# A change to a kernel

A Trainium2 kernel in raw Bass. Each change is traced through the code before it is run; then its result is given, and at the end why.

## The inputs

From the reference program:

~~~python
D_MODEL = 1024
BATCH = 1
SEQ = 1024
DEPTH = 1
D_MIX = D_MODEL
ATTN_HEADS = 8
ATTN_KV_HEADS = 2
ATTN_HEAD_DIM = 64
ATTN_GROUP = ATTN_HEADS // ATTN_KV_HEADS
WINDOW = 128
BLOCK = 128
N_BUCKETS = 32
MAX_DISTANCE = 128
GDN_HEADS = 4
GDN_HEAD_DIM = 128
CONV_K = 5
CHUNK = 64
N_DIR = 2
D_FF = 4 * D_MODEL
EPS = 1e-6
ATTN_Q = ATTN_HEADS * ATTN_HEAD_DIM
ATTN_KV = ATTN_KV_HEADS * ATTN_HEAD_DIM
GDN_W = GDN_HEADS * GDN_HEAD_DIM
D_IN = ATTN_Q + 2 * ATTN_KV + 4 * GDN_W + 2 * N_DIR * GDN_HEADS
SPLIT_POINTS = (ATTN_Q,
                ATTN_Q + ATTN_KV,
                ATTN_Q + 2 * ATTN_KV,
                ATTN_Q + 2 * ATTN_KV + 3 * GDN_W,
                ATTN_Q + 2 * ATTN_KV + 4 * GDN_W,
                ATTN_Q + 2 * ATTN_KV + 4 * GDN_W + N_DIR * GDN_HEADS)
N_BRANCH = 3
BRANCH_WIDTH = D_MODEL // 2
POOL_WINDOWS = (2, 4, 8, 16)
N_POOL_GROUPS = len(POOL_WINDOWS)
POOL_GROUP = BRANCH_WIDTH // N_POOL_GROUPS
CONV_K_2 = 3
SB_HEAD_DIM = 64
def setup_inputs(seed=0):
    out = dict(first_inputs(seed))
    for name, value in second_inputs(seed + 1).items():
        if name != "x":
            out[name + "_2"] = value
    return out
def setup_inputs(seed=0):
    import zlib
    import numpy as np
    out = dict(_drawn_inputs(seed))
    spreads = {}
    factors = {'norm_mix_w': 2.724,
     'attn_sink': 64.0,
     'gdn_norm_w': 4.465,
     'conv_b_2': 8.0,
     'norm_ffn_w': 8.0}
    for name, (base, spread) in spreads.items():
        noise = np.random.default_rng([zlib.crc32(name.encode()), seed]).standard_normal(out[name].shape)
        drawn = base * np.exp(spread * noise) if base else spread * noise
        out[name] = __import__('jax').numpy.asarray(drawn.astype(out[name].dtype))
    for name, factor in factors.items():
        out[name] = (out[name] * factor).astype(out[name].dtype)
    return out
~~~

## The kernel

This version passes the check below. Parts that the changes do not touch are left out, as marked.

~~~python
import math
from collections import namedtuple
from contextlib import ExitStack
import numpy as np
import concourse.bass as bass
from concourse import mybir
F32 = mybir.dt.float32
F32R = mybir.dt.float32r
ALU = mybir.AluOpType
ACT = mybir.ActivationFunctionType
S = 1024
NEG = -1.0e30
# ... lines 13 to 26 left out
PAIR_TURNS = [(i, t) for t in (0, 2) for i in range(EARLY)] + [(0, 6), (1, 6)]
PAIR_TURNS += [(g + i, t) for g in (0, 2) for t in ((1, 3, 4, 5, 6) if g else (1, 3, 4, 5)) for i in range(2)]
PAIR_TURNS += [(i, t) for i in range(EARLY, 16) for t in range(7)]
def pair_banks():
    turn = {x: n for n, x in enumerate(PAIR_TURNS)}
    free, bank, was = [(n - 6, n, None) for n in range(6)], [], []
    for n, (i, t) in enumerate(PAIR_TURNS):
# ... lines 34 to 38 left out
        free.append(((turn[i, 4] if t == 6 and turn[i, 4] > n else n) + 1, got[1], n))
# ... lines 40 to 48 left out
class Waits:
    def __init__(self, e):
        self.e, self.seen = e, {}
    def wait_ge(self, *events):
        most = {}
        for sem, value in events:
            most[sem.name] = sem, max(value, most.get(sem.name, (sem, 0))[1])
        for sem, value in most.values():
            if self.seen.get(sem.name, 0) < value:
                self.seen[sem.name] = value
                self.e.wait_ge(sem, value)
class Rehearsal:
    def __init__(self):
        self.after, self.ns, self.table = [], 0.0, None
    def wait_ge(self, *events):
        self.after += events
# ... lines 65 to 78 left out
    def activation(self, out, in_, f, **kw):
        self.ns += 165 + 0.87 * width(out) + 93 * sum(not isinstance(x, (int, float)) for k, x in kw.items())
        self.table = TABLE_OF.get(f, self.table)
# ... lines 82 to 106 left out
class Plan:
# ... lines 108 to 111 left out
        self.rings, self.slot, self.before = {}, {}, {}
    def ring(self, name, n):
        self.rings[name] = n
    def add(self, engine, name, *key, rank=5, ring=None, frees=None, behind=()):
        self.steps.append((engine, name, key, rank, ring, frees, behind))
# ... lines 117 to 119 left out
    def done(self, name, *key):
        if self.value is None:
            return name, key
        return self.sems[self.group(name, key)], self.value[name, key]
    def part(self, name, key, n):
        if self.value is None:
            return name, key
        return self.sems[self.group(name, key)], self.value[name, key] - self.parts[name] + n
    def tick(self, name, *key):
        if self.value is None:
            return None, 1
        return self.sems[self.group(name, key)], 16 if self.engine[name] == "sp" else 1
    def bank(self, name, *key):
        return self.slot.get((name, key), 0)
    def freed(self, name, *key):
        if self.value is None or (name, key) not in self.before:
# ... lines 136 to 139 left out
        for engine, name, key, rank, ring, frees, behind in self.steps:
# ... lines 141 to 144 left out
    def settle(self, programs):
        info = self.rehearse(programs)
        seq = {k: n for n, k in enumerate(info)}
        after, next_of, left = {}, {}, {}
# ... lines 149 to 166 left out
        def start(q, k):
            t = max(clock[q], when[k])
            ring = info[k][4]
            if ring is not None and len(taken[ring]) >= self.rings[ring]:
# ... lines 171 to 177 left out
        for _ in range(len(info)):
            best = None
            for q, ks in ready.items():
                pick = None
                for k in ks:
                    t = start(q, k)
                    c = (max(t, clock[q] + 40), info[k][3], seq[k], k)
                    if pick is None or c < pick:
                        pick = c
                if pick and pick[0] < math.inf and (best is None or pick[0] < best[0]):
                    best = (pick[0], q, pick[3])
            assert best is not None, ("no step can start", {q: ks[:8] for q, ks in ready.items()})
# ... lines 190 to 193 left out
            if q == "act" and r.table is not None:
# ... lines 195 to 200 left out
            if ring is not None:
# ... lines 202 to 206 left out
            for x in after.get(k, ()):
                when[x] = max(when.get(x, 0.0), ends[k])
            for x in (*after.get(k, ()), *next_of.get(k, ())):
# ... lines 210 to 217 left out
        for q, ks in order.items():
            for name, key in ks:
                g = self.group(name, key)
                count[g] = count.get(g, 0) + (self.parts.get(name, 1) * (16 if q == "sp" else 1))
# ... lines 222 to 224 left out
class Memory:
    def __init__(self, nc, A, ctx):
        names = [0]
        def at(kb, shape, dt=F32):
            names[0] += 1
            return nc.alloc_sbuf_tensor_at(f"t{names[0]}", shape, dt, offset=BASE + int(kb * KB))
        def many(kb, step, n, shape, dt=F32):
            return [at(kb + step * i, shape, dt) for i in range(n)]
        def scratch(name, shape):
            return nc.dram_tensor(name, shape, F32, kind="Internal").ap()
        self.A = A
        self.banks = [ctx.enter_context(nc.psum_tensor(f"bank{i}", [128, 512], F32)) for i in range(8)]
        half = [128, 512]
        assert A["cst"].shape[1] * 4 <= 8.25 * KB
        self.cst = at(0, [128, A["cst"].shape[1]])
        self.raw = many(12, 4, 2, [128, 8, 128])
        self.whi = many(20, 4, 3, [128, 8, 128], F32R)
        self.wlo = many(32, 4, 3, [128, 8, 128], F32R)
        self.XH, self.XL = at(44, [128, 8, S], F32R), at(76, [128, 8, S], F32R)
        self.xin = at(108, [128, 8, S])
        self.sqr1, self.acc1, self.rb1 = many(140, 2, 3, half), many(146, 2, 2, half), many(196.5, 2, 2, half)
        self.kF, self.qF = at(108, [128, 4, S]), at(124, [128, 4, S])
        self.kT, self.vT = at(140, [128, 8, 512]), at(156, [128, 8, 512])
        self.kaF, self.vaT = at(172, [128, S]), at(176, [128, 8, 128])
        self.raws = many(180, 4.125, 2, [128, S + 4])
        self.tmp = many(188.5, 4, 2, [128, S])
        self.sqt, self.abF = at(200.5, [128, S]), at(176, [16, S])
        self.rows, self.gT = at(11, [128, 64]), at(9, [128, 128])
        self.gu, self.gw = at(205, [128, 8, 8]), at(205.25, [128, 8, 8])
        self.small = at(205.5, [128, 9, 64])
        self.G = {n: self.small[:, i, :].rearrange("p (n j) -> p n j", j=8) for i, n in enumerate(("g", "beta", "ngc", "kds", "egl"))}
        self.hb, self.oh, self.bv = at(11.5, [33, 8]), at(172, [33, 512]), at(174, [8, 512])
        self.kkst, self.kkS, self.Z = many(182, 2, 3, [128, 4, 128]), at(180, [128, 2, 16, 16]), at(180, [128, 2, 2, 16, 2, 16])
        self.L, self.outer, self.gS = at(200.5, [128, 2, 2, 16, 16]), at(9.5, [128, 256]), at(204.5, [128, 2, 2, 2, 16])
        self.C16 = [at(o, [128, 4, 2, 16]) for o in (204, 204.5, 205, 8.25)]
        self.kk_scr, self.inv_scr = scratch("kk_scr", [8, 128, 512]), scratch("inv_scr", [2, 8, 32, 512])
        self.qa_scr, self.z_scr = scratch("qa_scr", [4, 128, S]), scratch("z_scr", [4, 128, S])
        self.gT_scr, self.bias_scr = scratch("gT_scr", [128, 128]), scratch("bias_scr", [8, 512])
        self.U = []
        for kb in (12, 48):
            u = {n: many(kb + 2 * i, 16, 2, [128, 4, 128]) for i, n in enumerate(("EB", "D", "AT", "TT", "QK", "kd", "qd", "kE"))}
            u["T"], u["P"] = u["D"], u["EB"]
            u["S"], u["r"] = at(kb + 32, [128, 4, 128]), at(kb + 34, [128, 4, 128])
            self.U.append(u)
        self.bias, self.prob = many(84, 6, 2, [128, 4, 384]), many(96, 6, 2, [128, 4, 384])
        self.oF, self.pT = at(180, [128, 4, S]), many(196, 2, 2, half)
        self.qaB, self.ao = at(200, [128, 4, 128]), at(202, [128, 4, 128])
        self.sm, self.sqg = at(11.25, [128, 2, 64]), at(9, [128, 4, 128])
        self.attn_scr = scratch("attn_scr", [4, 128, S])
        self.H = at(108, [128, 8, S])
        self.yA, self.yG = many(140, 2, 4, half), many(148, 2, 4, half)
        self.acc, self.rb, self.sc = many(188, 2, 2, half), many(192, 2, 2, half), many(197, 2, 2, half)
        self.sqr3 = self.sqr4 = many(201, 2, 3, half)
# ... lines 278 to 284 stand in the diff
        self.hid_first = [{6: self.sc[0], 0: self.sc[1]}, {6: at(220, half), 0: self.acc[0]}, {6: self.sqr3[0], 0: self.sqr3[1]}, {6: self.acc[1], 0: self.sqr3[2]}]
        row = [128, 4, 128]
        self.R1 = [at(44 + 32 * l + 4 * k, row) for k0 in (0, 4) for l in range(2) for k in range(k0, k0 + 4)]
        self.R2 = [at(46 + 32 * l + 4 * k, row) for l in range(2) for k in range(8)]
        self.R3 = many(140, 2, 16, row)
        self.wrow = many(12, 2, 2, row)
        self.xrow = [at(o, half) for o in (16, 18, 220)]
        self.xs = [(at(o, half, F32R), at(o + 2, half, F32R)) for o in (208, 212, 192, 216)]
        self.q1, self.u2 = many(172, 2, 4, half), many(180, 2, 4, half)
        self.u3 = self.q1
        self.pairs = [dict(q=at(145 + 12 * i, [128, S]), k=at(149 + 12 * i, [128, S]), v=at(153 + 12 * i, [128, 8, 128])) for i in range(2)]
        self.e2, self.m2, self.w2 = (many(o, 4, 2, [128, S]) for o in (169, 177, 185))
        self.wT, self.yS = many(193, 2, 2, half), [at(201, [128, S]), at(120, [128, S])]
        self.plw, self.stage = at(205.5, [128, 4, 128]), many(108, 4, 3, [128, S])
        self.w16, self.pool_t = many(124, 4.0625, 2, [128, S + 16]), many(132.25, 4, 3, [128, S])
        self.mask = [at(9, [128, 128], F32R), at(9.5, [128, 128], F32R)]
        self.y_scr, self.g_scr = scratch("y_scr", [3, 4, 128, S]), scratch("g_scr", [36, 128, S])
        self.BH, self.BL = at(145, [128, 12, 512], F32R), at(169, [128, 12, 512], F32R)
        self.ld = many(132.25, 2, 6, half)
        self.MH, self.ML, self.OF = at(44, [128, 8, 512], F32R), at(60, [128, 8, 512], F32R), at(76, [128, 8, 512])
        self.gl, self.mg, self.xr = many(92, 2, 6, half), many(104, 2, 2, half), at(108, [128, 8, 512])
        self.sqr5, self.acc5, self.rb5 = many(193, 2, 3, half), many(199, 2, 2, half), many(203, 2, 2, half)
    def C(self, name, a=0, b=None):
        o, n = self.A["cst_at"][name]
        return self.cst[:, o + a:o + (n if b is None else b)]
    def x(self, x):
        if x[0] in ("X1", "Y", "X2", "X3"):
            return self.XH, self.XL
        return {"B": (self.BH, self.BL), "M": (self.MH, self.ML)}[x[0]]
    def weight(self, n):
        i, a = (1 + n % 6 // 2) % 3, 4 * (n % 2)
        return self.whi[i][:, a:a + 4, :], self.wlo[i][:, a:a + 4, :]
    def pair_operand(self, t, k):
        if t in (0, 2):
            return [x[:, k + 2 * t, 0:512] for x in (self.XH, self.XL)]
        if t in (3, 6):
            return [x[:, k + (4 if t == 6 else 0), 512:1024] for x in (self.XH, self.XL)]
        return [x[:, k, :] for x in self.T[{1: 2, 4: 1, 5: 4}[t]]]
    def hid_tile(self, i, t):
        return (self.hid_first[i] if i < EARLY and t in (0, 6) else self.hid[i % 2])[t]
    def pair_raw(self, i, r):
        return self.raw[r] if i % 2 else self.rawE[r]
    def row_of(self, first):
        return bass.AP(tensor=self.gT_scr.tensor, offset=first * 128, ap=[[0, 128], [1, 512]])
HALF = [slice(0, 512), slice(512, 1024)]
def x_events(x, kt, half):
    if x[0] == "X1":
        return ("x1h", half, kt), ("x1l", half, kt)
    if x[0] == "Y":
        return (("yah", half, kt), ("yal", half, kt)) if kt < 4 else (("zh", half, kt - 4), ("zlo", half, kt - 4))
    if x[0] == "X3":
# ... lines 336 to 359 left out
class Bulk:
    def __init__(self):
        self.jobs, self.at, self.stage = [], {}, {}
        tile = 0
        def put(stage, tile, w0, nk, x, x0, half, kind, arg, nbanks, early=()):
            n = len(self.jobs) - self.stage.setdefault(stage, len(self.jobs))
            self.at[kind, arg, half] = len(self.jobs)
            bank = early[n] if n < len(early) else (n - len(early)) % nbanks
# ... lines 368 to 396 left out
def tensor_engine(e, q, K):
    M, B, p = K.mem, K.bulk, K.plan
    C, banks, done, part, tick = M.C, M.banks, p.done, p.part, p.tick
    ident, ones = C("ident"), C("ones")
    def products(b, i):
        j = B.jobs[b]
        ps, hi, lo = banks[j.bank], M.whi[K.at3(j.tile)], M.wlo[K.at3(j.tile)]
        XH, XL = M.x(j.x)
        hs = slice(0, 512) if j.x[0] in ("B", "M") else HALF[j.half]
        if i == 0:
            q.wait_ge(*[done(*x) for x in K.bank_free(b)])
            q.wait_ge(done("whi", j.tile))
        for k in range(*j.parts[i]):
# ... lines 410 to 413 left out
            q.wait_ge(done("wlo", j.tile))
# ... lines 415 to 562 left out
    def fsum(h):
        q.wait_ge(done("hac", 3, h, 7), *[done(*x) for x in K.p2_end])
# ... lines 565 to 573 left out
    def fa(i, t):
        n, ps = K.turn[i, t], banks[K.pair_bank[K.turn[i, t]]]
        q.wait_ge(*[done(*x) for x in K.pair_bank_free(i, t)])
        hi, lo = M.weight(n)
        for k in range(4):
            high, low = pair_events(t, k)
            last = three(ps[:, :], (hi[:, k, :], lo[:, k, :]), M.pair_operand(t, k), ([done("vh", n), done(*high)], [done("vl", n)], [done(*low)]),
                         k == 0, k == 3)
        last.then_inc(*tick("fa", i, t))
    def fb(t, k):
# ... lines 584 to 587 left out
        for m in range(4):
            ps = banks[OUT_BANKS[t % 2][m]]
            last = three(ps[:, :], (hi[:, m, :], lo[:, m, :]), [y[:, :] for y in M.xs[x % 4]],
                         ([done("vh", n), done("xh", t, k)], [done("vl", n)], [done("xlo", t, k)]), k == 0, k == 15)
# ... lines 592 to 650 left out
def scalar_engine(e, q, K):
    M, B, p = K.mem, K.bulk, K.plan
    C, banks, done, part, tick, G = M.C, M.banks, p.done, p.part, p.tick, M.G
# ... lines 654 to 662 left out
    def whi(n):
        q.wait_ge(done("wload", n), *[done(*x) for x in K.weight_slot(n)])
        nk = M.A["w_tiles"][n][1]
        copy(M.whi[K.at3(n)][:, 0:nk, :], M.raw[K.at2(n)][:, 0:nk, :]).then_inc(*tick("whi", n))
    def vh(n):
        src, after = K.weight_source(n)
        q.wait_ge(done(*after), *[done(*x) for x in K.pair_slot(n)])
        copy(M.weight(n)[0], src).then_inc(*tick("vh", n))
# ... lines 671 to 807 left out
    def zh(h, j):
        q.wait_ge(done("zm", h, j), *[done(*x) for x in K.p2_end])
        copy(M.XH[:, 4 + j, HALF[h]], M.yG[j][:, :]).then_inc(*tick("zh", h, j))
    def hsq(st, h, m):
        o = K.sum_order(st, h, m)
        if st == 3:
            q.wait_ge(done("evd", B.at["h", (3, m), h]), *[done(*x) for x in K.p2_end])
# ... lines 815 to 841 left out
    def fe(i):
        q.wait_ge(done("fa", i, 0), *[done(*x) for x in K.tile_freed(i, 6)])
        copy(M.hid_tile(i, 6)[:, :], banks[K.pair_bank[K.turn[i, 0]]][:, :]).then_inc(*tick("fe", i))
# ... lines 845 to 914 left out
    return {"whi": whi, "sq1": sq1, "nr": nr, "x1h": x1h, "ev": ev, "btc": btc, "cw": cw, "silu": silu, "sqk": sqk, "kr": kr, "ktc": ktc, "vtc": vtc,
            "vatc": vatc, "vsilu": vsilu, "gb": gb, "ge": ge, "gf": gf, "kkc": kkc, "lex": lex, "ebx": ebx, "ltt": ltt, "cn": cn, "gsq": gsq, "gq": gq, "zs": zs, "gr": gr, "ae": ae,
            "atc": atc, "yah": yah, "zh": zh, "hsq": hsq, "hsq2": hsq2, "fr": fr, "x2h": x2h, "th": th, "fe": fe, "fsq": fsq, "xh": xh, "f1": f1, "vh": vh, "na": na, "nc": nc, "x3h": x3h, "mask": mask,
            "vc": vc, "se": se, "sx": sx, "stc": stc, "bs": bs, "bh": bh, "gsig": gsig, "mh": mh, "osq": osq, "or": orr}
def vector_engine(e, q, K):
    M, B, p = K.mem, K.bulk, K.plan
    C, banks, done, part, tick, G = M.C, M.banks, p.done, p.part, p.tick, M.G
# ... lines 922 to 947 left out
    def cv(m):
        raw, y = M.raws[m % 2], M.tmp[m % 2]
        dst = y[:, :] if m >= 8 else (M.kF if m < 4 else M.qF)[:, m % 4, :]
        q.wait_ge(done("cw", m))
        for j in range(1, 5):
# ... lines 953 to 955 left out
            stt(y[:, :] if j < 4 else dst, raw[:, j:j + S], w, y[:, :], ALU.mult, ALU.add).then_inc(*tick("cv", m))
# ... lines 957 to 1101 left out
    def zm(h, j):
        z = M.yG[j][:, :]
        q.wait_ge(done("zl", h, j), *[done("gn", *K.norm_of(n)) for n in range(4 * h, 4 * h + 4)])
        tt(z, M.oF[:, j, HALF[h]], z, ALU.mult).then_inc(*tick("zm", h, j))
    def gg():
        q.wait_ge(done("c0"), *[done(*x) for x in K.p2_end])
# ... lines 1108 to 1156 left out
            tt(y, y, ps[:, :], ALU.mult).then_inc(*tick("evd", b))
        elif j.kind in ("pg", "cg", "sg", "mg", "sv"):
            n = B.stg[j.kind, j.arg]
            q.wait_ge(done("nc", h), *[done(*x) for x in K.stage_freed(n)])
            tt(M.stage[n % 3][:, c], ps[:, :], M.sc[h][:, :], ALU.mult).then_inc(*tick("evd", b))
        else:
            n = 24 * h + 3 * j.arg + int(j.kind[1])
            g = M.gl[n % 6]
            out = g
            q.wait_ge(done("gsig", n))
            if j.kind == "b0":
                out = M.mg[j.arg % 2]
                q.wait_ge(*[done(*x) for x in K.merge_freed(h, j.arg)])
            tt(out[:, :], g[:, :], ps[:, :], ALU.mult).then_inc(*tick("evd", b))
    def hac(st, h, m):
        o = K.sum_order(st, h, m)
        q.wait_ge(done("hsq", st, h, m))
        if m:
            q.wait_ge(done("hac", st, h, m - 1))
        else:
            q.wait_ge(*[done(*x) for x in K.p2_end])
        add_square(("hac", st, h, m), h, m, M.acc[h], M.sqr3[o % 3], m == 0)
    def hac2(h, m):
        was = K.sum_before(h, m)
        q.wait_ge(done("hsq2", h, m))
        if was is not None:
            q.wait_ge(done("hac2", h, was))
        else:
            q.wait_ge(done("hst", 0, 5))
        add_square(("hac2", h, m), h, m, M.sc[h], M.sqr4[(K.sum_order(4, h, m) + 1) % 3], was is None)
    def xn(h, kt):
        x = M.H[:, kt, HALF[h]]
        q.wait_ge(done("fr", h), done("ho", kt // 2, h), done("hsq", 3, h, kt))
        stt(x, x, C("g_ffn", kt, kt + 1), M.rb[h][:, :], ALU.mult, ALU.mult).then_inc(*tick("xn", h, kt))
    def x2l(h, kt):
        q.wait_ge(done("x2h", h, kt), done("xn", h, kt))
        low(M.XL[:, kt, HALF[h]], M.H[:, kt, HALF[h]], M.XH[:, kt, HALF[h]]).then_inc(*tick("x2l", h, kt))
    def tx(c, k):
        def x(m, h):
            return M.H[:, m, HALF[h]]
        if c == 3:
            q.wait_ge(done("xn", 1, k), done("xn", 1, k + 4))
            tt(x(k, 1), x(k + 4, 1), x(k, 1), ALU.subtract).then_inc(*tick("tx", c, k))
        elif c == 2:
            q.wait_ge(done("tx", 3, k), done("x2h", 0, k), done("x2l", 0, k), done("xn", 0, k))
            tt(x(k, 0), x(k, 1), x(k, 0), ALU.add).then_inc(*tick("tx", c, k))
        else:
            h = 1 if c == 1 else 0
            q.wait_ge(done("tx", 2, k), done("x2h", h, k + 4), done("x2l", h, k + 4))
            tt(x(k + 4, h), x(k + 4, h), x(k, 0), ALU.subtract).then_inc(*tick("tx", c, k))
    def tl(c, k):
# ... lines 1208 to 1215 stand in the diff
        a, b = slice(0, 4), slice(4, 8)
        q.wait_ge(done("wpair", i, 0), done("wpair", i, 1))
        if c == 3:
            tt(r1[:, a, :], r0[:, a, :], r1[:, a, :], ALU.subtract).then_inc(*tick("ws", i, c))
        elif c == 2:
            q.wait_ge(done("ws", i, 3))
            if i >= 2:
                q.wait_ge(*[done(x, K.turn[i - 2, 1]) for x in ("vh", "vl")])
            tt(s2, r1[:, b, :], r1[:, a, :], ALU.subtract).then_inc(*tick("ws", i, c))
        else:
            q.wait_ge(done("ws", i, 2))
            if i >= EARLY:
                q.wait_ge(*[done(x, K.turn[i, 0 if c == 1 else 2]) for x in ("vh", "vl")])
            if c == 1:
                tt(r0[:, a, :], s2, r0[:, a, :], ALU.add).then_inc(*tick("ws", i, c))
            else:
                tt(r0[:, b, :], r0[:, b, :], s2, ALU.subtract).then_inc(*tick("ws", i, c))
    def pair_bank(i, t):
        return banks[K.pair_bank[K.turn[i, t]]][:, :]
    def fu2(i):
        q.wait_ge(done("fa", i, 1), done("fe", i), *[done(*x) for x in K.tile_freed(i, 3)])
        tt(M.hid_tile(i, 3)[:, :], M.hid_tile(i, 6)[:, :], pair_bank(i, 1), ALU.add).then_inc(*tick("fu2", i))
    def fc11(i):
        q.wait_ge(done("fa", i, 2), done("fe", i), *[done(*x) for x in K.tile_freed(i, 0)])
        tt(M.hid_tile(i, 0)[:, :], M.hid_tile(i, 6)[:, :], pair_bank(i, 2), ALU.add).then_inc(*tick("fc11", i))
    def fu3(i):
        q.wait_ge(done("fa", i, 3), done("fu2", i), *[done(*x) for x in K.tile_freed(i, 2)])
        tt(M.hid_tile(i, 2)[:, :], M.hid_tile(i, 3)[:, :], pair_bank(i, 3), ALU.add).then_inc(*tick("fu3", i))
    def fc22(i):
        q.wait_ge(done("fa", i, 4), done("fu3", i), done("fu2", i), done("fc11", i))
        tt(M.hid_tile(i, 6)[:, :], M.hid_tile(i, 2)[:, :], pair_bank(i, 4), ALU.add).then_inc(*tick("fc22", i))
    def fu4(i):
        x = M.hid_tile(i, 3)[:, :]
        q.wait_ge(done("fa", i, 4), done("fu3", i))
        tt(x, x, pair_bank(i, 4), ALU.add).then_inc(*tick("fu4", i))
    def fc21(i):
        x = M.hid_tile(i, 2)[:, :]
        q.wait_ge(done("fa", i, 5), done("fc22", i))
        tt(x, x, pair_bank(i, 5), ALU.add).then_inc(*tick("fc21", i))
    def fc12(i):
        x = M.hid_tile(i, 3)[:, :]
        q.wait_ge(done("fa", i, 6), done("fu4", i))
        tt(x, x, pair_bank(i, 6), ALU.add).then_inc(*tick("fc12", i))
    def ft3(i):
        x = M.hid_tile(i, 3)[:, :]
        q.wait_ge(done("fsq", i, 6), done("fsq", i, 3))
        tt(x, M.hid_tile(i, 6)[:, :], x, ALU.subtract).then_inc(*tick("ft3", i))
    def ft2(i):
        q.wait_ge(done("ft3", i), done("fsq", i, 0), *[done(*x) for x in K.tile_freed(i, 1)])
        tt(M.hid_tile(i, 1)[:, :], M.hid_tile(i, 3)[:, :], M.hid_tile(i, 0)[:, :], ALU.add).then_inc(*tick("ft2", i))
# ... lines 1266 to 1269 left out
    def wc(t, k):
# ... lines 1271 to 1276 left out
        else:
            q.wait_ge(done("wc", 1, k), done("wb", 2, k), *[done(x, 112 + 16 * y + k) for x in ("vh", "vl") for y in range(2)])
# ... lines 1279 to 1407 left out
    return dict(pads=pads, nacc=nacc, x1l=x1l, cv=cv, kn=kn, ga=ga, gc=gc, gd=gd, lmul=lmul, zi=zi, sol=sol, zt=zt, dd=dd, a1=a1, a2=a2, qkm=qkm, lp=lp, lt=lt, cr=cr, cO=cO, cs=cs,
                gn=gn, am=am, as1=as1, as2=as2, ao=ao, yal=yal, zm=zm, gg=gg, evd=evd, hac=hac, hac2=hac2, x2l=x2l, xn=xn, tx=tx, tl=tl, ws=ws, fu2=fu2, fu3=fu3, fc11=fc11, fu4=fu4, fc22=fc22, fc21=fc21, fc12=fc12, ft3=ft3, ft2=ft2,
                xlo=xlo, wc=wc, f2=f2, f3=f3, f4=f4, f5=f5, fu=fu, f6=f6, f7=f7, x3l=x3l, rs=rs,
                wz=wz, cz=cz, pl=pl, pf=pf, pc=pc, smin=smin, ss=ss, so=so, bm1d=bm1d, bm2=bm2, bld=bld, macc=macc, oac=oac, og=og, ofd=ofd)
def gpsimd_engine(e, q, K):
    M, B, p = K.mem, K.bulk, K.plan
    done, part, tick, G = p.done, p.part, p.tick, M.G
# ... lines 1415 to 1418 left out
    def wlo(n):
        nk = M.A["w_tiles"][n][1]
        q.wait_ge(done("whi", n), done("wload", n), *[done(*x) for x in K.weight_slot(n)])
        low(M.wlo[K.at3(n)][:, 0:nk, :], M.raw[K.at2(n)][:, 0:nk, :], M.whi[K.at3(n)][:, 0:nk, :]).then_inc(*tick("wlo", n))
# ... lines 1423 to 1462 left out
    def zlo(h, j):
        q.wait_ge(done("zh", h, j), done("zm", h, j))
        low(M.XL[:, 4 + j, HALF[h]], M.yG[j][:, :], M.XH[:, 4 + j, HALF[h]]).then_inc(*tick("zlo", h, j))
    def vl(n):
        src, after = K.weight_source(n)
        q.wait_ge(done("vh", n), done(*after), *[done(*x) for x in K.pair_slot(n)])
        low(M.weight(n)[1], src, M.weight(n)[0]).then_inc(*tick("vl", n))
# ... lines 1470 to 1476 left out
        t, after, o, h = ((M.q1[m], "f1", m, 0), (M.u3[m], "f4", 4 + m, 1), (M.u3[m], "f4", 4 + m, 0), (M.u2[m], "fu", m, 1))[c]
# ... lines 1478 to 1480 left out
    def hacp(h, m):
        acc, sq = M.acc[h][:, :], M.sqr4[K.sum_order(4, h, m) % 3][:, :]
        was = K.sum_before(h, m)
        q.wait_ge(done("hsq", 4, h, m))
        if was is None:
            q.wait_ge(done("fsum", h), done("hst", 3, 5))
            e.tensor_copy(acc, sq).then_inc(*tick("hacp", h, m))
        else:
            q.wait_ge(done("hacp", h, was))
            e.tensor_tensor(acc, acc, sq, ALU.add).then_inc(*tick("hacp", h, m))
    def gcs(i, f):
        w = M.w16[B.w16["cx", i] % 2][:, 16 + 512 * f:528 + 512 * f]
        q.wait_ge(done("evd", B.at["gc", i, f]), done("nc", f))
        e.tensor_tensor(w, w, M.sc[f][:, :], ALU.mult).then_inc(*tick("gcs", i, f))
    def gbs(i, f):
        y = M.stage[B.stg["gc", i] % 3][:, HALF[f]]
        q.wait_ge(done("evd", B.at["gb", i, f]), done("nc", f))
        e.tensor_tensor(y, y, M.sc[f][:, :], ALU.mult).then_inc(*tick("gbs", i, f))
    def bm1p(h, x):
        y, z = (M.ld[K.ld_slot(h, x, k)] for k in range(2))
        q.wait_ge(done("by", h, x), done("bg", h, x))
        e.tensor_tensor(y[:, :], y[:, :], z[:, :], ALU.mult).then_inc(*tick("bm1p", h, x))
    def blp(h, x):
        q.wait_ge(done("bh", h, x), done("bm2", h, x))
        low(M.BL[:, x, :], M.ld[K.ld_slot(h, x, 0)][:, :], M.BH[:, x, :]).then_inc(*tick("blp", h, x))
    def ml(h, m):
        q.wait_ge(done("mh", h, m), done("macc", h, m, 2))
        low(M.ML[:, m, :], M.mg[m % 2][:, :], M.MH[:, m, :]).then_inc(*tick("ml", h, m))
    def ofp(h, m):
        q.wait_ge(done("og", h, m), done("xr", h))
        e.tensor_tensor(M.xr[:, m, :], M.xr[:, m, :], M.OF[:, m, :], ALU.add).then_inc(*tick("ofp", h, m))
    return dict(wlo=wlo, lm=lm, tex=tex, sc=sc, csc=csc, ap=ap, zlo=zlo, vl=vl, ft1=ft1, ft4=ft4, fg=fg, hacp=hacp, gcs=gcs, gbs=gbs, bm1p=bm1p, blp=blp, ml=ml, ofp=ofp)
def sync_engine(e, q, K):
    M, B, p = K.mem, K.bulk, K.plan
    A, done, tick = M.A, p.done, p.tick
    def start(out, in_, *step):
        e.dma_start(out, in_).then_inc(*tick(*step))
    def c0():
        start(M.cst[:, 0:A["cst_head"]], A["cst"][:, 0:A["cst_head"]], "c0")
    def c1():
        start(M.cst[:, A["cst_head"]:], A["cst"][:, A["cst_head"]:], "c1")
    def x(g, h):
        start(M.xin[:, 2 * g:2 * g + 2, HALF[h]], A["xT"][:, 2 * g:2 * g + 2, HALF[h]], "x", g, h)
    def rows():
        start(M.rows[:, 0:24], A["rows"], "rows")
    def hb():
        start(M.hb[0:32, :], A["rel_bias"], "hb")
    def oh():
        start(M.oh[:, :], A["onehot"], "oh")
    def wload(n):
        src, nk = A["w_tiles"][n]
# ... lines 1532 to 1542 stand in the diff
    def wb(c, k):
        rows = slice(128 * k + (0 if c < 2 else 2048), 128 * k + 128 + (0 if c < 2 else 2048))
        rest = slice(0, 512) if c in (0, 2) else slice(512, 1024)
        dst = {0: M.R1, 1: M.R2, 3: M.R3}.get(c)
        dst = M.wrow[k % 2] if dst is None else dst[k]
        if c == 0:
            q.wait_ge(done("fa", 15, 0 if k < 8 else 2))
            if k >= 4:
                q.wait_ge(done("vh", 112 + k - 4))
        elif c in (1, 3):
            q.wait_ge(done("fa", 15, 6))
            if k >= 4:
                q.wait_ge(done("wc", 1, k - 4))
        elif k >= 2:
            q.wait_ge(done("vh", 112 + 16 * c + k - 2), done("vl", 112 + 16 * c + k - 2), *([done("wc", 2, k - 2)] if c == 2 else []))
        elif c == 2:
            q.wait_ge(*[done(x, K.turn[15, t]) for t in (0, 2, 4, 6) for x in ("vh", "vl")])
        else:
            q.wait_ge(done("vh", 112 + 46 + k), done("vl", 112 + 46 + k), done("wc", 2, 14 + k))
        start(flat(dst[:, :, :]), A["wf2"][rows, rest], "wb", c, k)
    def xl(p_, k):
        n = 16 * p_ + k
        q.wait_ge(done("hst", k, 5))
        if n >= 3:
            q.wait_ge(done("xh", (n - 3) // 16, (n - 3) % 16), done("xlo", (n - 3) // 16, (n - 3) % 16))
        elif n < 2:
            q.wait_ge(*[done(x, K.turn[15, t]) for t in (3, 5) for x in ("vh", "vl")])
        else:
            q.wait_ge(done("hst", 1, 5))
        start(M.xrow[n % 3][:, :], M.hid_scr[k, p_], "xl", p_, k)
    def hst(i, t):
        if t in (0, 2, 6, 3):
            q.wait_ge(done("fsq", i, t) if t != 3 else done("ft3", i))
        else:
            q.wait_ge(done({1: "ft2", 4: "ft1", 5: "ft4"}[t], i))
        start(M.hid_scr[i, t], M.hid_tile(i, t)[:, :], "hst", i, t)
    def ho(g, h):
        q.wait_ge(*[done("evd", B.at["h", (3, m), h]) for m in (2 * g, 2 * g + 1)])
        start(M.h_scr[:, 2 * g:2 * g + 2, HALF[h]], M.H[:, 2 * g:2 * g + 2, HALF[h]], "ho", g, h)
    def hx2(g, h):
        gate = {(0, 0): (2, 0), (1, 0): (2, 3), (2, 1): (3, 0), (3, 1): (3, 3), (2, 0): (3, 6), (3, 0): (3, 9), (0, 1): (3, 12), (1, 1): (3, 14)}[g, h]
        q.wait_ge(done("ho", g, h), done("hst", 14, 5), done("hst", 15, 5), done("fb", *gate))
        start(M.H[:, 2 * g:2 * g + 2, HALF[h]], M.h_scr[:, 2 * g:2 * g + 2, HALF[h]], "hx2", g, h)
    def b3():
        q.wait_ge(done("btc"))
        start(M.bias_scr, M.bv[:, :], "b3")
    def gT_out():
        q.wait_ge(done("gf"))
        start(M.gT_scr, M.gT[:, :], "gT_out")
    def qa_out(j):
        q.wait_ge(*[done("evd", B.at["qa", j, f]) for f in range(2)])
# ... lines 1594 to 1655 left out
    def ya(h, j):
        q.wait_ge(*[done("aout", 4 * h + 3)], *[done(*y) for y in K.p2_end])
# ... lines 1658 to 1660 left out
    def zl(h, j):
        q.wait_ge(done("z_out", j), *[done(*y) for y in K.p2_end])
        if h:
            q.wait_ge(done("zh", 0, j), done("zlo", 0, j))
        start(M.yG[j][:, :], M.z_scr[j, :, HALF[h]], "zl", h, j)
    def hx(g, h):
        q.wait_ge(*[done(*y) for y in K.p2_end])
# ... lines 1668 to 1712 left out
    return dict(wpre=wpre, wpair=wpair, wb=wb, xl=xl, hst=hst, ho=ho, hx2=hx2, c0=c0, c1=c1, x=x, rows=rows, hb=hb, oh=oh, wload=wload, b3=b3, gT_out=gT_out, qa_out=qa_out, z_out=z_out, kk_out=kk_out, kk_in=kk_in, gS=gS, inv_out=inv_out, inv_in=inv_in, gcl=gcl, bel=bel, abias=abias,
                aq=aq, aout=aout, ya=ya, zl=zl, hx=hx, xs=xs, plw=plw, ys1=ys1, g_out=g_out, p_out=p_out, s_out=s_out, by=by, bg=bg, gld=gld, xr=xr,
                o0=o0, o1=o1)
class Kernel:
    def __init__(self, nc, A, out, ctx):
# ... lines 1718 to 1722 left out
        self.turn = {x: n for n, x in enumerate(PAIR_TURNS)}
# ... lines 1724 to 1730 left out
        self.p2_end = [("co", 0, 7), ("co", 1, 7), ("aout", 7)]
# ... lines 1732 to 1744 left out
    def bank_free(self, b):
# ... lines 1746 to 1750 left out
        p4 = {0: [("f6", 0)], 1: [("f6", 1)], 4: [("f7", 0)], 5: [("f7", 1)]}.get(j.bank)
# ... lines 1752 to 1761 left out
    def raw_freed(self, n):
        if n == 31:
            return [(x, 112 + 94 + k) for x in ("vh", "vl") for k in range(2)]
        if n == 32:
            return [(x, 6, k) for x in ("xh", "xlo") for k in (13, 14, 15)]
        got = [("whi", n - 2), ("wlo", n - 2)] if n >= 2 else []
# ... lines 1768 to 1773 left out
    def weight_source(self, n):
# ... lines 1775 to 1780 left out
        if i < EARLY and t in (0, 2):
            return M.pre[i][:, 2 * t:2 * t + 4, :], ("wpre", i)
        if t == 1:
            return M.s2[i % 2][:, :, :], ("ws", i, 2)
        a = {0: 0, 4: 0, 3: 0}.get(t, 4)
        after = {0: ("wpair", i, 0), 2: ("wpair", i, 0), 3: ("ws", i, 3), 4: ("ws", i, 1), 5: ("wpair", i, 1), 6: ("ws", i, 4)}[t]
        return M.pair_raw(i, 1 if t in (3, 5) else 0)[:, a:a + 4, :], after
    def pair_bank_free(self, i, t):
        n = self.turn[i, t]
        if self.pair_was[n] is not None:
# ... lines 1791 to 1799 left out
    def block_dead(self, m, h):
# ... lines 1801 to 1803 left out
        return got + {3: [("tx", 2, k)], 2: [("tx", 1, k), ("tx", 4, k)]}.get(c, [])
    def tile_freed(self, i, t):
        where = HID_AT[i % 2][t]
        if i < EARLY and t in (0, 6):
            return self.p2_end + ([("fsum", 0)] if (i, t) == (1, 0) else [("fsum", 1), ("hac", 3, 1, 7)] if i >= 2 else [])
        return self.block_dead(*where) + ([("hst", i - 2, 5)] if i >= 2 else [])
    def row_slot(self, n):
# ... lines 1811 to 1814 left out
        if n == 3:
            return [("ws", 15, 1), ("ws", 15, 4)] + [(x, self.turn[i, 1]) for x in ("vh", "vl") for i in (14, 15)]
        return [(x, self.turn[14, t]) for x in ("vh", "vl") for t in range(7)] + [("ws", 14, 1), ("ws", 14, 4)]
# ... lines 1818 to 1848 left out
    def w16_freed(self, n):
        if n < 2:
            return self.p3_out
        kind, i = self.w16_keys[n - 2]
        return [("cz" if kind == "cx" else "pf", i)]
    def stage_freed(self, n):
        if n < 3:
            return self.p3_out
        kind, i = self.stage_keys[n - 3]
        return [{"gc": ("ys1", i), "sv": ("vc", i, 1)}.get(kind, ("g_out", kind, i))]
    def branch_at(self, h, x):
        return 12 * h + ((8, 9, 10, 11, 0, 1, 2, 3, 4, 5, 6, 7).index(x) if h == 0 else x)
    def ld_slot(self, h, x, k):
        return (2 * self.branch_at(h, x) + k) % 6
    def ld_freed(self, h, x, k):
        was = self.branch_at(h, x) - 3
        if was < 0:
            return []
        h0 = was // 12
        x0 = (8, 9, 10, 11, 0, 1, 2, 3, 4, 5, 6, 7)[was] if h0 == 0 else was - 12
        return [("bm2", h0, x0)] if k else list(x_events(("B", h0), x0, h0))
    def branch_freed(self, h):
        return [("mm", self.bulk.at["b2", 7, 0])] if h else [("so", 3, 7)]
    def merged_freed(self, h):
        return [("mm", self.bulk.at["o", 7, 0])] if h else self.p4_end
    def merge_freed(self, h, m):
        was = 8 * h + m - 2
        return [("mh", was // 8, was % 8), ("ml", was // 8, was % 8)] if was >= 0 else []
    def gate_freed(self, n):
        h, m, br = n // 24, n % 24 // 3, n % 3
        return [("evd", self.bulk.at["b0", m, h]) if br == 0 else ("macc", h, m, br)]
SIGNALS = {
    "bulk_pe": "mp mm", "first_pe": "nsum ksum ktr vtr vatr gtr gcum gt2 bt kkb",
    "prep_pe": "kk qk la lb lx", "chain_pe": "cR cT co ckd", "gnorm_pe": "gs", "attn_pe": "aqk atr apv", "ffnorm_pe": "fsum n1 n2", "hidden_pe": "fa", "out_pe": "fb",
    "stick_pe": "sl st sv vt pm", "outnorm_pe": "osum",
    "weights_act": "whi", "first_act": "sq1 nr x1h zs btc cw silu sqk kr ktc vtc vatc vsilu gb ge gf kkc lex", "evac_act": "ev",
    "prep_act": "ebx ltt", "chain_act": "cn", "gnorm_act": "gsq gr", "attn_act": "ae atc",
    "mix_act": "yah zh", "ffnorm_act": "hsq hsq2 gq fr na nc", "x2_act": "x2h x3h th", "pair_act": "fe fsq f1", "row_act": "xh", "weights2_act": "vh", "stick_act": "mask vc se sx stc",
    "last_act": "bs bh gsig mh osq or",
    "first_dve": "nacc x1l pads cv kn ga gc gd lmul zi sol zt", "prep_dve": "dd a1 a2 qkm lp lt",
    "chain_dve": "cr cO cs", "gnorm_dve": "gn", "attn_dve": "am as1 as2 ao", "mix_dve": "yal zm gg", "evac_dve": "evd", "ffnorm_dve": "hac hac2",
    "x2_dve": "xn x2l x3l tx tl", "weights_dve": "ws wc", "pair_dve": "fu2 fu3 fu4 fc11 fc22 fc21 fc12 ft3 ft2 f2 f3 f4 f5 fu f6 f7", "row_dve": "xlo", "residual_dve": "rs", "conv2_dve": "wz cz", "pool_dve": "pl pf pc", "stick_dve": "smin ss so",
    "last_dve": "bm1d bm2 bld macc oac og ofd",
    "weights_pool": "wlo", "base_pool": "lm", "prep_pool": "sc tex", "chain_pool": "csc", "attn_pool": "ap", "mix_pool": "zlo",
    "weights2_pool": "vl", "pair_pool": "ft1 ft4 fg", "ffnorm_pool": "hacp", "conv2_pool": "gcs gbs", "branch_pool": "bm1p blp", "merge_pool": "ml", "out_pool": "ofp",
    "d_c0": "c0", "d_c1": "c1", "d_rows": "rows", "d_hb": "hb", "d_oh": "oh", "d_b3": "b3", "d_gT": "gT_out", "d_inv": "inv_out", "d_xs": "xs", "d_plw": "plw",
    "d_pool": "p_out", "d_xr": "xr", "d_o0": "o0", "d_o1": "o1",
}
def signals(B, K):
    g = {step: sem for sem, steps in SIGNALS.items() for step in steps.split()}
# ... lines 1899 to 1905 stand in the diff
    g["hst"] = lambda i, t: f"d_hid{i % 2}"
    g["ho"] = lambda i, h: f"d_x{i}{h}"
    g["hx2"] = lambda i, h: f"d_x{i}{h}"
    g["qa_out"] = lambda j: f"d_t{j % 2}"
    g["z_out"] = lambda h: f"d_t{h % 2}"
    g["kk_out"] = lambda n: f"d_ko{n % 3}"
    g["kk_in"] = lambda n: f"d_blk{n}"
    g["gS"] = lambda h: f"d_gs{h}"
    g["inv_in"] = lambda d, i: f"d_in{d}{i % 2}"
    g["gcl"] = lambda d, i: f"d_gc{d}{i % 2}"
    g["bel"] = lambda d, i: f"d_be{d}{i % 2}"
    g["abias"] = lambda i: f"d_bias{i}"
    g["aq"] = "d_qa"
    g["aout"] = "d_ao"
    g["ya"] = lambda h, j: f"d_ya{j}"
    g["zl"] = lambda h, j: f"d_zl{j}"
    g["ys1"] = lambda i: f"d_s{B.stg['gc', i] % 3}"
    g["g_out"] = lambda kind, i: f"d_s{B.stg[kind, i] % 3}"
    g["s_out"] = lambda i: f"d_y{i % 2}"
    g["by"] = lambda h, x: f"d_l{K.ld_slot(h, x, 0)}"
    g["bg"] = lambda h, x: f"d_l{K.ld_slot(h, x, 1)}"
    g["gld"] = lambda n: f"d_g{n % 6}"
    return g
PARTS = dict(mp=0, fsq=2, wc=2, nr=2, kr=2, gb=5, ebx=2, gr=2, fr=2, na=2, nc=2, gq=2, se=2, cv=4, gc=5, gd=2, lmul=2, sol=2, lm=2, kk_in=4, gS=4, inv_out=4, as1=2, as2=2, cz=3, pf=2, ss=3)
PARTS["or"] = 2
def first_layer(p, K):
    B = K.bulk
    add = p.add
    add("sp", "c0", rank=0.5)
    for h in range(2):
        for g in range(4):
            add("sp", "x", g, h, rank=1 + 2 * h)
    add("sp", "c1", rank=4)
    for name in ("rows", "hb", "oh"):
        add("sp", name, rank=5)
    add("dve", "pads")
    for h in range(2):
        for kt in range(8):
            add("act", "sq1", h, kt, rank=2)
            add("dve", "nacc", h, kt, rank=2)
        add("pe", "nsum", h, rank=1)
        add("act", "nr", h, rank=1)
        for kt in range(8):
            add("act", "x1h", h, kt, rank=0.5)
            add("dve", "x1l", h, kt, rank=0.5)
    add("pe", "bt")
    add("act", "btc")
    add("sp", "b3")
    for m in range(12):
        add("act", "cw", m, rank=3)
# ... lines 1956 to 1977 left out
        add(engine, name, rank=4)
# ... lines 1979 to 2042 left out
        before = [("atr", (n - 1, K.blocks(n - 1) - 1))] if n else []
# ... lines 2044 to 2046 left out
                add("dve", "am", g, n, j, rank=r)
        add("dve", "as1", n, rank=r)
        for g in range(2):
            add("act", "ae", g, n, rank=r)
        add("dve", "as2", n, rank=r)
        for g in range(2):
            add("pool", "ap", g, n, rank=r)
        for s in range(K.blocks(n)):
            add("pe", "atr", n, s, rank=r, ring="attn", frees=[("atc", (g, n, s)) for g in range(2)])
            for g in range(2):
                add("act", "atc", g, n, s, rank=r)
            add("pe", "apv", n, s, rank=r)
        add("dve", "ao", n, rank=5)
        add("sp", "aout", n)
    for h in range(2):
        for j in range(4):
            add("sp", "zl", h, j, rank=3 + h)
            add("sp", "ya", h, j, rank=3 + h)
            add("dve", "zm", h, j, rank=3 + h)
            add("act", "zh", h, j, rank=3 + h)
            add("pool", "zlo", h, j, rank=3 + h)
            add("act", "yah", h, j, rank=3 + h)
            add("dve", "yal", h, j, rank=3 + h)
        for g in range(4):
            add("sp", "hx", g, h, rank=5 + h)
    add("dve", "gg")
    add("act", "gq")
    for h in range(2):
        for m in range(8):
            add("act", "hsq", 3, h, m, rank=2)
            add("dve", "hac", 3, h, m, rank=0.8)
        for g in range(4):
            add("sp", "ho", g, h, rank=2)
        add("pe", "fsum", h, rank=1)
        add("act", "fr", h, rank=1)
        for kt in (4, 5, 6, 7, 0, 1, 2, 3) if h else range(8):
            add("dve", "xn", h, kt, rank=1)
            if h == 0 or kt >= 4:
                add("act", "x2h", h, kt, rank=1)
                add("dve", "x2l", h, kt, rank=1)
    for k in range(4):
        for c, r in ((3, 1), (2, 1), (1, 1.4), (4, 1.6)):
            add("dve", "tx", c, k, rank=r)
            add("act", "th", c, k, rank=r + 0.2 * (c == 3))
            add("dve", "tl", c, k, rank=r + 0.2 * (c == 3))
    for i in range(EARLY):
        add("sp", "wpre", i, rank=2)
    for n in range(224):
        add("act", "vh", n, rank=1.8)
        add("pool", "vl", n, rank=1)
    for i in range(16):
# ... lines 2098 to 2104 stand in the diff
        add("dve", "fu4", i, rank=1)
        for t, name in ((0, "fc11"), (6, "fc22"), (2, "fc21"), (3, "fc12")):
            add("dve", name, i, rank=1)
            add("act", "fsq", i, t, rank=1.5)
        add("dve", "ft3", i, rank=2.5)
        add("dve", "ft2", i, rank=2.5)
        add("pool", "ft1", i, rank=2.5)
        add("pool", "ft4", i, rank=2.5)
        was = []
        for t in STORED:
            add("sp", "hst", i, t, rank=3, behind=was)
            was = [("hst", (i, t))]
    for t in range(7):
        for k in range(16):
            for c in {0: (0,), 1: (1, 3), 2: (2,), 5: (5,)}.get(t, ()):
                add("sp", "wb", c, k, rank=2)
            add("sp", "xl", t, k, rank=2)
            if t in (1, 2):
                add("dve", "wc", t, k, rank=2)
            add("act", "xh", t, k, rank=0.8)
            add("dve", "xlo", t, k, rank=0.8)
    for h in range(2):
        for g in range(4):
            add("sp", "hx2", g, h, rank=4)
    for m in range(4):
        add("act", "f1", m, rank=2.5)
        for name in ("f2", "f3", "f4", "f5", "fu", "f6", "f7"):
            add("dve", name, m, rank=0.5 if name == "f7" else 2.5)
        for c in range(4):
            add("pool", "fg", c, m, rank=2)
    for h, m in K.sums[4]:
        add("act", "hsq2", h, m, rank=2)
        add("act", "hsq", 4, h, m, rank=3)
        add("dve", "hac2", h, m, rank=2)
        add("pool", "hacp", h, m, rank=3)
    for h in range(2):
        add("pe", "n2", h, rank=1)
        add("act", "nc", h, rank=1)
        add("pe", "n1", h, rank=3)
        add("act", "na", h, rank=3)
        for kt in range(8):
            add("act", "x3h", h, kt, rank=1 if h else 3)
            add("dve", "x3l", h, kt, rank=1 if h else 3)
    for h in range(2):
        for kt in range(8):
            add("dve", "rs", h, kt, rank=7)
        for k in range(4):
            add("sp", "xs", h, k, rank=7)
def second_layer(p, K):
    B, add = K.bulk, p.add
# ... lines 2155 to 2222 left out
def build(nc, A, out):
    ctx = ExitStack()
    K = Kernel(nc, A, out, ctx)
# ... lines 2226 to 2230 left out
    for n in range(len(A["w_tiles"])):
        p.add("sp", "wload", n, rank=2 if n else 0)
        p.add("act", "whi", n, rank=2)
        p.add("pool", "wlo", n, rank=0)
# ... lines 2235 to 2385 left out
~~~

## The check

Each version is built for the chip and then run in the instruction-level simulator with its race detector on. The run must end, and the outputs must be finite and agree with the reference within bounds. A version can fail by a data race, a semaphore race, a deadlock, NaN or inf, wrong values, a read of memory that it has not written, or a refusal by the build. The simulator fills memory that was never written with NaN and refuses most reads of bytes that still belong to an earlier tile. The race detector takes semaphore waits and drains, with what follows from them, as order. Queue order serves between TensorE's matmuls and transposes, except in the row-tile case below; on another engine it does not order a compute instruction's write after an earlier compute instruction's read, whatever the distance. It also counts as data races, when nothing orders them, two engines on one PSUM bank and 32-partition quadrant, reads included; two matmuls from different row tiles of one tiling mode into one bank and quadrant; and two Pool instructions in which different Q7 cores both read or both write the same 16 partitions, the cores being counted from each operand's start partition. A wait on an engine's compute instruction covers its earlier compute instructions. Most reads of SBUF or PSUM bytes last written under another tensor's name are refused, padding included.

## Change 1, to the kernel above

~~~diff
--- before.py
+++ after.py
@@ -278,7 +278,7 @@
         self.gg, self.gq = at(196, [128, 8]), at(196.25, [128, 8])
         self.x_scr, self.h_scr, self.hid_scr = scratch("x_scr", [128, 8, S]), scratch("h_scr", [128, 8, S]), scratch("hid_scr", [16, 7, 128, 512])
         self.T = {t: (at(o, [128, 4, 512], F32R), at(o + 8, [128, 4, 512], F32R)) for t, o in ((1, 140), (4, 156), (2, 172))}
-        self.pre = [self.raw[1], self.raw[0], at(168, [128, 8, 128]), at(152, [128, 8, 128])]
+        self.pre = [at(o, [128, 8, 128]) for o in (180, 184, 168, 152)]
         self.rawE, self.s2 = many(208, 4, 2, [128, 8, 128]), many(216, 2, 2, [128, 4, 128])
         tile = lambda m, h: at(108 + 4 * m + 2 * h, half)
         self.hid = [{t: tile(*x) for t, x in places.items()} for places in HID_AT]
@@ -1208,8 +1208,9 @@
         m, h = {3: (k, 1), 2: (k, 0), 1: (k + 4, 1), 4: (k + 4, 0)}[c]
         hi, lo = (M.XH[:, k, HALF[1]], M.XL[:, k, HALF[1]]) if c == 3 else (x[:, k, :] for x in M.T[c])
         q.wait_ge(done("th", c, k), done("tx", c, k))
-        if c in (1, 4) and k >= 2:
-            q.wait_ge(*[done(x, K.turn[3 if c == 1 else 2, t]) for t in (0, 2) for x in ("vh", "vl")])
+        early = {(1, 2): 3, (1, 3): 3, (4, 2): 2, (4, 3): 2, (2, 0): 0, (2, 1): 0, (2, 2): 1, (2, 3): 1}.get((c, k))
+        if early is not None:
+            q.wait_ge(*[done(x, K.turn[early, t]) for t in (0, 2) for x in ("vh", "vl")])
         low(lo, M.H[:, m, HALF[h]], hi).then_inc(*tick("tl", c, k))
     def ws(i, c):
         (r0, r1), s2 = (M.pair_raw(i, x) for x in range(2)), M.s2[i % 2][:, :, :]
@@ -1532,11 +1533,13 @@
         q.wait_ge(*[done(*x) for x in K.raw_freed(n)])
         start(M.raw[K.at2(n)][:, 0:nk, :], src, "wload", n)
     def wpre(i):
-        q.wait_ge(*([done("whi", 29 + i), done("wlo", 29 + i)] if i < 2 else [done(x, 1, j) for x in ("zh", "zlo") for j in (2, 3)]))
+        if i:
+            q.wait_ge(done("vh", K.turn[i - 1, 0]))
+        q.wait_ge(*[done(*x) for x in K.p2_end], *([done(x, 1, j) for x in ("zh", "zlo") for j in (2, 3)] if i == 3 else []))
         start(M.pre[i][:, :, :], A["wf1"][i], "wpre", i)
     def wpair(i, r):
         if i == 1:
-            q.wait_ge(*[done(x, K.turn[1 - r, t]) for t in (0, 2) for x in ("vh", "vl")])
+            q.wait_ge(done("whi", 30 - r), done("wlo", 30 - r))
         elif i:
             q.wait_ge(*[done(x, K.turn[i - 2, t]) for t in range(7) if i - 2 >= EARLY or t not in (0, 2) for x in ("vh", "vl")])
         start(M.pair_raw(i, r)[:, :, :], A["wf1"][i + 16 * r], "wpair", i, r)
@@ -1899,7 +1902,7 @@
     g["x"] = lambda i, h: f"d_x{i}{h}"
     g["hx"] = lambda i, h: f"d_x{i}{h}"
     g["wload"] = lambda n: f"d_w{K.at2(n)}"
-    g["wpre"] = lambda i: f"d_w{1 - i}" if i < 2 else f"d_wpre{i}"
+    g["wpre"] = "d_wpre"
     g["wpair"] = lambda i, r: f"d_w{r}" if i % 2 else f"d_we{r}"
     g["wb"] = lambda c, k: f"d_wb{k % 4}" if c == 0 else f"d_blk{c // 3 * 4 + k % 4}" if c in (1, 3) else f"d_wr{k % 2}"
     g["xl"] = lambda t, k: f"d_xl{(16 * t + k) % 3}"
@@ -2098,7 +2101,7 @@
         for x in range(2):
             add("sp", "wpair", i, x, rank=2)
         for c in (3, 2, 1, 4):
-            add("dve", "ws", i, c, rank=1.3)
+            add("dve", "ws", i, c, rank=0.7 if i < 2 else 1.7)
         add("act", "fe", i, rank=1)
         add("dve", "fu2", i, rank=1)
         add("dve", "fu3", i, rank=1)
~~~

### Trace

1. The diff, hunk by hunk.
 - `self.pre`: `pre[0]` moves from `raw[1]` to 180 KB and `pre[1]` from `raw[0]` to 184 KB. `pre[2]` and `pre[3]` stay at 168 and 152. Each [128, 8, 128] fp32 tile is 4 KB per partition.
 - `tl`: a table gives the early index whose `vh`/`vl` turns are awaited. Cases (1,2..3) and (4,2..3) are kept, and (2,0..3) are new.
 - `wpre`: the waits on `whi`/`wlo` 29 and 30 go. New are `vh(turn[i-1, 0])` for i > 0 and `p2_end` for all. The wait on `zh`/`zlo` (1, 2..3) stays only for i = 3.
 - `wpair(1, r)`: it now waits on `whi`/`wlo` 30 - r instead of early `vh`/`vl` turns.
 - `g["wpre"]`: all four loads share semaphore `d_wpre`.
 - `ws`: ranks become 0.7 for i < 2 and 1.7 otherwise.

2. Which new-region neighbours does `tl` meet? `T[2]` is (at 172, at 180), 8 KB each. Its low half holds row k at 180+2k: k = 0, 1 cover 180 to 184 (`pre[0]`), and k = 2, 3 cover 184 to 188 (`pre[1]`). The table gives 0, 0, 1, 1, and the wait names both `vh` and `vl` for t = 0 and 2, the only turns that read `pre`. `T[1]` low is 148 to 156, so k = 2, 3 meet `pre[3]`. `T[4]` low is 164 to 172, so k = 2, 3 meet `pre[2]`. Every later overwriter of this kind waits on the right readers.

3. Could those `tl` waits close a cycle? Turns 0 to 7 are (0,0), (1,0), (2,0), (3,0), (0,2), ..., (3,2), with EARLY = 4 as the four entries of `pre` show. Their operands from `pair_operand` for t in (0, 2) are `XH`/`XL` columns 0 to 512, not `T`. `tl(1, 2)` already waited on turn 7, and `tl(2, 2)` now waits on turn 5, an earlier one. No printed edge leads from those turns to `tl`.

4. `wpair(1, r)` writes `raw[r]`. The old code put `pre[0]` in `raw[1]` after `whi`/`wlo` 29, and `pre[1]` in `raw[0]` after 30. So `raw[0]` goes with 30 and `raw[1]` with 29. The new 30 - r gives 30 for r = 0 and 29 for r = 1, which are the last bulk readers of each. The semaphore `d_w{r}` last counted that `wload`, whose completion `whi` awaited.

5. `d_wpre` carries 16, 32, 48, 64. Can two of its DMAs be in flight at once? `wpre(1)` waits on `vh(turn[0,0])`, and `vh` waits on `("wpre", 0)` through `weight_source`. `wpre(2)` waits likewise on `vh(turn[1,0])`, and `wpre(3)` on `vh(turn[2,0])`. Each increment set is complete before the next DMA starts, so the counts cannot mix.

6. Who held 180 to 188 before `pre[0]` and `pre[1]`? `raws`, `kkS` and `Z` are first-phase tenants. The later one is `self.oF = at(180, [128, 4, S])`: 16 KB from 180 to 196. `oF[:, 0, :]` is 180 to 184, exactly `pre[0]`. `oF[:, 1, :]` is 184 to 188, exactly `pre[1]`.

7. When does `oF` die? `zm(h, j)` does `tt(z, M.oF[:, j, HALF[h]], z, ALU.mult)` after `zl(h, j)` and four `gn` steps. `zl` itself waits on `p2_end` before its DMA is issued. So every `zm`, `zm(0, 0)` and `zm(1, 0)` included, runs after `p2_end`.

8. What does `wpre(0)` wait on? For i = 0 there is no `vh` wait and no `zh`/`zlo` wait, only `K.p2_end` = `co 0,7`, `co 1,7`, `aout 7`. These are two TensorE steps and an output DMA; none implies `zm` or `zh`. The DMA of `A["wf1"][0]` into 180 to 184 is therefore free to run while `oF[:, 0, :]` is still to be read.

9. Does place in the sync queue supply the missing order? A sync step such as `ho(g, 1)` waits on `evd` of the attention output product, which needs Y rows and so `zm(1, *)`; if `wpre(0)` stood behind it, the order would follow. `settle` picks by start time and then rank. `wpre(0)` becomes startable at `p2_end` with rank 2, while `zl` also needs `p2_end` and has rank 3 + h, and `ho` needs the whole product chain. By the printed key `wpre(0)` goes ahead of `zl(0, 0)`, hence ahead of the DMA that `zm(0, 0)` waits for. Nothing printed in `add("sp", "wpre", i, rank=2)` holds it behind. Some lines of `settle` are left out, but the comparison key is printed.

10. Do other users of `oF` space make do with `p2_end`? `acc` at 188 and `rb` at 192 overlay `oF[:, 2..3]`. `hac` names `p2_end`, but it also waits on `hsq`, which waits on `evd` of the h jobs, which lies behind `zm` of that half. That data path protects them; a load of weights from DRAM has none.

11. `wpre(1)` into 184 to 188 waits on `vh(0)`. Whether that follows the last `zm` rests on `pair_slot`, which is left out, so it stays open. `wpre(2)` at 168 lies over old `vT`, and `wpre(3)` keeps its wait for `yG[2..3]` at 152 to 156.

12. The `ws` rank change reorders DVE work, but `ws` still names its `wpair` and `vh`/`vl` waits. No new access arises.

13. Weighing: an unguarded pair is the `wpre(0)` DMA write to 180..184 KB against the VectorE read of `oF[:, 0, :]` in `zm(0..1, 0)`. The Trainium skill's page on DMA says the ordering an author has is the completion semaphore, and none makes this load wait for that read. The detector should report an unordered write and read. If the load lands first, the same overlap could instead appear as a refused read of bytes written under another name, or as wrong values. The expected first failure is a data race.

Verdict before the run: it fails with a data race (chance of passing: 5 in 100).

### Result

The version read memory that it had not written, or went out of bounds.

~~~text
RuntimeError: Attempt to read data for sbuf tensor t92_140 (id: 97) accessed memory that's potentially conflicting with
  - t125_173 (line 230, 
~~~

## Trying a fix

Steps 6 to 8 found this fault. The refused read is of `t92`, which counts out as `oF`; the conflicting `t125` is `pre[0]` at 180 KB. `wpre(0)` lacks a wait on `zm(1, 0)`; `pre[1]` likewise needs `zm(1, 1)` named, where step 11 stayed open.

~~~diff
--- before.py
+++ after.py
@@ -1536,5 +1536,5 @@
         if i:
             q.wait_ge(done("vh", K.turn[i - 1, 0]))
-        q.wait_ge(*[done(*x) for x in K.p2_end], *([done(x, 1, j) for x in ("zh", "zlo") for j in (2, 3)] if i == 3 else []))
+        q.wait_ge(*[done(*x) for x in K.p2_end], *([done("zm", 1, i)] if i < 2 else [done(x, 1, j) for x in ("zh", "zlo") for j in (2, 3)] if i == 3 else []))
         start(M.pre[i][:, :, :], A["wf1"][i], "wpre", i)
     def wpair(i, r):
~~~

`zm(1, i)` follows `zm(0, i)`, because `zl(1, i)` waits on `zh(0, i)` and `zlo(0, i)`, and both follow the needed `gn` steps. So each load lands after the last read of its row of `oF`. No printed wait leads from a weight load back to `zm`, so no cycle is expected. What remains is a hidden second fault, such as a left-out reader of 168 to 172 KB or a slot rule resting on the old order. Chance of passing: 85 in 100.

The patched version passed the check.

The pass bears out the cause, and the patch cures the fault, though the patched version was not run on a chip. `pre[1]` "likewise needs `zm(1, 1)` named" is not proven: `pair_slot` is left out, and no run tested that wait alone. That `zm` closes the reads of `oF` leans on left-out `gn` lines. Load 0 can no longer run before `zm(1, 0)`, and load 1 now names `zm(1, 1)`; the rest of the change stays.

## Why change 1 failed

The deciding rule, that most reads of bytes last written under another tensor's name are refused, is in the check. Before the change `pre[0]` and `pre[1]` lay in `raw[1]` and `raw[0]`, away from `oF`, and waited for `whi`/`wlo` 29 and 30. The reader refused is likely `zm`, or a norm step before it.

A chip could be harmed: weights could replace the `oF` values that `zm` multiplies into `yG`. Not run on a chip.

The trace in hindsight. Steps 6 to 9 found the overlap and the missing wait; the fault is in step 13, which ranked "a data race" first and put the refused read as something that "could instead appear". Step 9 had already shown that `wpre(0)` goes ahead of `zl(0, 0)`, and `zm(0, 0)` waits for that load. `zm(1, 0)` comes later still, after `zh(0, 0)`, `zlo(0, 0)` and another `zl`. Issue order alone does not fix when a DMA lands, but `zm(0, 0)` waits for `zl(0, 0)`, which is issued behind `wpre(0)` on the sync queue, so the write was to be expected before that read of `oF`, across two tensor names, which the check refuses by its own rule.

Step 11 left `wpre(1)` at 184 to 188 KB open. The patched version names `zm(1, 1)` for it, so that its safety no longer rests on the left-out `pair_slot`.

To carry over. When a prefetch buffer is moved onto an older tensor's bytes, list that tensor's last readers and require the load to wait for them, directly or through steps that follow them. If the printed schedule puts the load ahead of another load on the same queue that such a reader waits for, as `wpre(0)` ahead of `zl(0, 0)` here, expect the refused read under another name, not only a race report.
